# A change to a kernel

A Trainium2 kernel in raw Bass. Each change is traced through the code before it is run; then its result is given, and at the end why.

## The inputs

From the reference program:

~~~python
D_MODEL = 1024
BATCH = 1
SEQ = 256
DEPTH = 2
DEC_BATCH = 8
DEC_SEQ = 4
PAST_LEN = 256
PAGE_SIZE = 128
HEAD_DIM = 64
H_A = 8
H_B = 8
MIX_W_EVEN = (H_A + H_B) * HEAD_DIM
DIL_PATTERNS = ((128, 1), (512, 4), (2048, 16))
WINDOW_MAX = 2048
DIL_Q_BLOCK = 64
SB_Q_BLOCK = 128
SB_BIAS_INIT = -6.0
H_C = 4
DK_C = 128
DV_C = 128
H_D = 16
P_D = 64
N_D = 64
G_D = 4
D_INNER_D = H_D * P_D
CONV_W = 4
CONV_DIM = D_INNER_D + 2 * G_D * N_D
MIX_W_ODD = H_C * DV_C + D_INNER_D
IN_W_ODD = 2 * H_C * DK_C + 2 * H_C * DV_C + D_INNER_D + CONV_DIM + H_D
CHUNK = 64
D_FF = 2816
N_EXPERTS = 8
TOP_K = 2
D_FF_E = 3584
N_EVEN = (DEPTH + 1) // 2
N_ODD = DEPTH // 2
EPS = 1e-6
kernel_name = 'hybrid_dilated_stickbreak_hgrn2_mamba2_step'
~~~

The reference program's inputs, by name, type and shape:

~~~text
x_prompt: float32 [1, 256, 1024]
x_sample: float32 [8, 4, 1024]
cache_win_k: float32 [8, 1, 256, 8, 64]
cache_win_v: float32 [8, 1, 256, 8, 64]
cache_sb_k: float32 [20, 1, 128, 8, 64]
cache_sb_v: float32 [20, 1, 128, 8, 64]
page_table: int32 [8, 2]
state_hgrn: float32 [8, 1, 4, 128, 128]
state_ssm: float32 [8, 1, 16, 64, 64]
state_conv: float32 [8, 1, 3, 1536]
norm_mix_even: float32 [1, 1024]
w_in_even: float32 [1, 1024, 3072]
w_out_even: float32 [1, 1024, 1024]
sb_bias: float32 [1, 8]
norm_ffn_even: float32 [1, 1024]
w1_ffn: float32 [1, 1024, 2816]
w3_ffn: float32 [1, 1024, 2816]
w2_ffn: float32 [1, 2816, 1024]
norm_mix_odd: float32 [1, 1024]
w_in_odd: float32 [1, 1024, 4624]
hgrn_lb_logits: float32 [2, 512]
hgrn_gain: float32 [1, 512]
conv_w: float32 [1, 4, 1536]
conv_b: float32 [1, 1536]
dt_bias: float32 [1, 16]
a_log: float32 [1, 16]
d_skip: float32 [1, 16]
ssm_gain: float32 [1, 1024]
w_out_odd: float32 [1, 1536, 1024]
norm_ffn_odd: float32 [1, 1024]
w_router: float32 [1, 1024, 8]
we1: float32 [1, 8, 1024, 3584]
we3: float32 [1, 8, 1024, 3584]
we2: float32 [1, 8, 3584, 1024]
norm_final: float32 [1024]
~~~

## The kernel

This version passes the check below. Parts that the changes do not touch are left out, as marked.

~~~python
# ... lines 1 to 4 stand in the diff
F32 = mybir.dt.float32
F32R = mybir.dt.float32r
I32 = mybir.dt.int32
ALU = mybir.AluOpType
ACT = mybir.ActivationFunctionType
AX = mybir.AxisListType.X
P = 128
D = 1024
DC = D // P
TP = 256
NB, NT = 8, 4
TS = NB * NT
T = TP + TS
TILES = ((0, P), (P, P), (TP, TS))
# ... lines 19 to 26 left out
HM = 16
NE = 8
FE = 3584
FEC = FE // P
EPS = 1e-6
# ... lines 32 to 35 left out
CAP = 96
GROUP = 32
# ... lines 38 to 44 left out
FIRST_DOWNS = 4
DOWN_SLOTS = 7
IN_ODD_BLOCKS = (6, 7, 8, 9, 1, 0, 3, 4, 5, 2)
DIL_PATTERNS = ((128, 1), (512, 4), (2048, 16))
VEC = {"norm_mix_even": 0, "norm_ffn_even": 8, "norm_mix_odd": 16, "norm_ffn_odd": 24, "norm_final": 32,
# ... lines 50 to 66 left out
    within = p % GROUP - GROUP
# ... lines 68 to 96 left out
    core = {k: np.asarray(v, np.float32) for k, v in c.items()}
# ... lines 98 to 131 left out
    at, out = 0, {}
# ... lines 133 to 136 left out
class Count:
    def __init__(self, sem):
        self.sem, self.total, self.base = sem, 0, 0
    def up(self, by=1):
        self.total += by
        return self.sem, by
    def at(self, n):
        assert self.base + n > 0
        return self.sem, self.base + n
    def all(self):
        return self.sem, self.total
class Kernel:
    def __init__(self, nc, ctx, ins, outs, core, attn):
        self.nc, self.ins, self.outs = nc, ins, outs
        self.ctx = ctx
# ... lines 152 to 154 left out
        self.ps = ctx.enter_context(nc.psum_tensor("ps", [P, 8, 512], F32))
        self.residual = self.sb(ctx, "residual", [P, DC, T])
        self.act = self.sb(ctx, "act", [P, DC, T])
        self.core = self.sb(ctx, "core", [P, self.core_n])
# ... lines 159 to 162 left out
    def sb(self, ctx, name, shape, dt=F32, **side):
        return ctx.enter_context(self.nc.sbuf_tensor(name, shape, dt, **side))
# ... lines 165 to 175 left out
    def count(self, name):
# ... lines 177 to 186 stand in the diff
    def const(self, name):
        a, b = self.core_at[name]
        return self.core[:, a:b]
# ... lines 190 to 192 left out
    def weight_blocks(self):
        i = self.ins
        cols = lambda w, a, n: (w[0].rearrange("(k p) n -> p k n", p=P)[:, :, a:a + n], "cols", n)
        rows = lambda w, a, n: (w[0].rearrange("(k p) n -> p k n", p=P)[:, a:a + n, :], "rows", n)
# ... lines 197 to 211 left out
    def stream(self, sp, upto):
        for n in range(self.issued, min(upto, len(self.blocks))):
            src, how, width = self.blocks[n]
# ... lines 215 to 218 left out
            if how == "pair":
                for w, name in enumerate(("w1_ffn", "w3_ffn")):
                    part = self.ins[name][0].rearrange("(k p) n -> p k n", p=P)[:, :, 256 * src:256 * src + 256]
# ... lines 222 to 229 left out
    def __init__(self, k, gain, parts, rstd, lead=0):
        self.k, self.parts, self.rstd, self.first, self.lead = k, parts, rstd, VEC[gain], lead
        self.rounded, self.rest = k.count("x_rounded"), k.count("x_rest")
        self.squared, self.folded, self.summed = k.count("squared"), k.count("sq"), k.count("sum")
# ... lines 234 to 245 left out
    def square(self, act):
        for n in range(2):
            at = slice(4 * n, 4 * n + 4)
            act.activation(self.k.act[:, at, :], self.k.residual[:, at, :], ACT.Square).then_inc(*self.squared.up())
# ... lines 250 to 302 left out
        at = slice(2 * n, 2 * n + 2)
# ... lines 304 to 309 left out
class GroupNorm:
    def __init__(self, k, x, rs):
        self.k, self.x, self.rs, self.scaled = k, x, rs, k.count("out")
        self.root = k.count("root")
    def roots(self, act, banks):
        for n, bank in enumerate(banks):
            act.activation(self.rs[:, 2 + n, :], self.k.ps[:, bank, 0:T], ACT.Ln, scale=1.0 / 256, bias=EPS).then_inc(*self.root.up())
        for n in range(2):
            act.wait_ge(*self.root.at(n + 1))
            act.activation(self.rs[:, 2 + n, :], self.rs[:, 2 + n, :], ACT.Exp, scale=-0.5).then_inc(*self.root.up())
    def scale(self, dve, j):
        y = self.x[:, j, :]
        if j == 4:
            dve.wait_ge(*self.root.at(4))
        dve.scalar_tensor_tensor(y, y, self.k.vec[:, 52 + j:53 + j], self.rs[:, j // 2, :], ALU.mult, ALU.mult).then_inc(*self.scaled.up())
class Split:
# ... lines 326 to 336 left out
        for h, (n, _, _, _) in enumerate(self.halves):
# ... lines 338 to 352 left out
    def round_hi(self, act, h):
        if h >= len(self.halves):
            return
        n, first, raw, _ = self.halves[h]
# ... lines 357 to 367 left out
    def products(self, pe, out, h, cols, rows, x, first, last, source=None, lo_at=None):
# ... lines 369 to 381 left out
class RouterHead:
    def __init__(self, k, work, early_up):
        self.k, self.early_up = k, early_up
        flat = k.act[:, :, :].rearrange("p c t -> p (c t)")
        self.rows = [flat[:, 0:D], flat[:, D:2 * D]]
        self.wr = flat[:, 2 * D:2 * D + 64].rearrange("p (c e) -> p c e", c=DC)
        self.lg = flat[:, 2 * D + 64:2 * D + 88].rearrange("p (i e) -> p i e", i=3)
        self.chosen = flat[:, 2 * D + 88:2 * D + 112].rearrange("p (i e) -> p i e", i=3)
# ... lines 390 to 397 stand in the diff
        self.wr_in, self.weighted, self.scored, self.turned, self.added, self.step = (k.count(n) for n in (
            "late_in", "weighted", "scored", "turned", "residual_added", "dve_step"))
    def turned_at(self, i, u):
        return self.k.ps[0:TILES[i][1], 1 + 3 * u + i, :]
    def load(self, sp):
        k = self.k
        sp.dma_start(self.wr, k.ins["w_router"][0].rearrange("(c p) e -> p c e", p=P)).then_inc(*self.wr_in.up(16))
        sp.dma_start(self.gain, k.ins["norm_ffn_odd"][0].unsqueeze(0).broadcast_to([P, D])).then_inc(*self.gains_in.up(16))
        sp.dma_start(self.last_gain, k.ins["norm_final"].unsqueeze(0).broadcast_to([P, D])).then_inc(*self.gains_in.up(16))
        for q in range(4):
            src = k.ins["norm_ffn_odd"][0].rearrange("(c q r) -> q c r", q=4, r=GROUP)[q:q + 1]
            sp.dma_start(self.gain_of_quarter[GROUP * q:GROUP * q + GROUP, :].rearrange("p (c r) -> p c r", c=DC), src.broadcast_to([GROUP, DC, GROUP]))\
# ... lines 410 to 420 stand in the diff
        k = self.k
# ... lines 422 to 432 stand in the diff
        for i, (a, n) in enumerate(TILES):
# ... lines 434 to 443 stand in the diff
            self.turn(pe, 0)
            self.turn(pe, 1)
# ... lines 446 to 472 stand in the diff
        def then(ins):
# ... lines 474 to 482 stand in the diff
        then(dve.tensor_tensor(eq[:, :, :, :], other, mine, ALU.is_equal))
        earlier = k.const("earlier_expert").rearrange("p (e f) -> p e f", e=NE).unsqueeze(1).broadcast_to([P, 3, NE, NE])
        then(dve.tensor_tensor(eq[:, :, :, :], eq[:, :, :, :], earlier, ALU.mult))
# ... lines 486 to 493 stand in the diff
    last = len(halves) - 1
    with ExitStack() as s:
# ... lines 496 to 498 left out
        piece = lambda buf, p: buf[:, :, D // PIECES * p:D // PIECES * p + D // PIECES]
        if source:
# ... lines 501 to 507 stand in the diff
                if source:
                    source.store_states(sp)
# ... lines 510 to 515 stand in the diff
                    if h or not norm:
                        sp_.await_hi(pe, h)
                    for m in range(DC):
# ... lines 519 to 525 left out
                        if hidden and h == 0 and m == 2 * ((total - 1) % 4):
                            pe.wait_ge(*hidden.scaled.at(2))
                        if hidden and h == last and m == 0:
                            pe.wait_ge(*hidden.rest.at(1))
# ... lines 530 to 536 left out
            def _(act):
                for h in range(len(halves)):
                    if source and h >= source.made:
                        act.wait_ge(*source.room)
                        act.wait_ge(*norm.scaled.at(2 * (h - source.made) + 2))
                        source.round_pair(act, h)
                    if norm and h == 0:
                        norm.roots(act, source.sum_banks)
                        for p in range(EARLY_PIECES, PIECES):
                            act.copy(piece(sp_.view(sp_.hi, 0), p), piece(halves[0][2], p)).then_inc(*sp_.hi_done.up())
                    elif h >= sp_.made:
                        sp_.round_hi(act, h)
                    if hidden and h == 1:
# ... lines 550 to 557 stand in the diff
                        act.wait_ge(*added.at(m + 1))
                        late.round_chunk(act, m, k.residual[:, m, :])
            @block.vector
            def _(dve):
# ... lines 562 to 582 left out
                for m in range(DC):
                    dve.wait_ge(*half_done.at(last + m + 1))
                    dve.tensor_tensor(k.residual[:, m, :], k.residual[:, m, :], k.ps[:, m, 0:T],
# ... lines 586 to 594 stand in the diff
    return eng.copy(out, in_) if eng.engine == mybir.EngineType.Activation else eng.tensor_copy(out, in_)
def stage_load_qkv(k, qkv, keys, bias, bias8, pages):
# ... lines 597 to 601 left out
    with ExitStack() as s:
        tok = k.sb(s, "tok", [P, 3, D])
        rows = k.sb(s, "rows", [P, P])
        parts = parts_of(k, s, "_qkv", DC)
        rstd = k.sb(s, "rstd_qkv", [P, T])
        const_in, vec_in, x_in, x_late, second_in = (k.count(n) for n in ("const_in", "vec_in", "x_in", "rows_in", "late_in"))
        turned, copied, vec_ready = k.count("turned"), k.count("copied"), k.count("first_ready")
# ... lines 609 to 611 left out
        norm = LateNorm(k, "norm_mix_even", parts, rstd)
        with k.stage() as block:
            sp_.start()
            @block.sync
            def _(sp):
                prompt = ins["x_prompt"][0].rearrange("(t p) d -> p t d", p=P)
                first = ins["w_in_even"][0].rearrange("(k p) n -> p k n", p=P)
# ... lines 619 to 636 left out
                def turn(c):
                    if c >= 6:
                        pe.wait_ge(*copied.at(c - 5))
                        pe.wait_ge(*norm.rest.at(c - 5))
                    for i, (a, n) in enumerate(TILES):
                        mm = pe.transpose(k.ps[:, bank_of(c), a:a + n], tok[0:n, i, P * c:P * c + P], ident[0:n, 0:n])
                    mm.then_inc(*turned.up())
# ... lines 644 to 711 left out
                def keep(c):
                    dve.wait_ge(*norm.rounded.at(c + 1))
                    dve.tensor_copy(k.residual[:, c, :], k.ps[:, bank_of(c), 0:T]).then_inc(*copied.up())
# ... lines 715 to 742 left out
def stage_attention(k, qkv, v_tokens, k_tokens, keys, soft0, prob, x, own, bias, bias8, pages):
# ... lines 744 to 746 left out
    W_S = PAST + TS
# ... lines 748 to 764 left out
        scored, taken, z_ready, exped, shifted, weighed, turned, copied, mixed, out = (k.count(n) for n in (
            "scored", "scores_taken", "z_ready", "exped", "shifted", "weighed", "turned", "copied", "mixed", "mixed_out"))
        copied_late, scaled, summed = k.count("copied_odd"), k.count("scaled"), k.count("summed")
        placed, keys_turned, scored_s, z_ready_s, exped_s, shifted_s, weighed_s, turned_s, copied_s, mixed_s, masked_s, collected_s, out_s = (k.count(n) for n in (
            "placed", "keys_turned", "scored_s", "z_ready_s", "exped_s", "shifted_s", "weighed_s", "turned_s", "copied_s", "mixed_s",
            "masked_s", "collected_s", "out_s"))
        keys_copied = (k.count("keys_copied_act"), k.count("keys_copied_dve"))
        keys_in = [k.count(f"keys_in{b}") for b in range(4)]
        vals_in, pages_in, bias_in, biased, zeroed = (k.count(n) for n in ("vals_in", "pages_in", "bias_in", "row_bias", "zeroed"))
        act_step, dve_step, v_stored = k.count("act_step"), k.count("dve_step"), k.count("stored")
# ... lines 775 to 845 left out
                def turn(i):
                    if i == 0:
                        pe.wait_ge(*weighed.at(1))
                        for eng in range(2):
                            pe.wait_ge(*kv_copied[eng].at(6))
                    if i >= 1:
                        pe.wait_ge(*copied.at(i))
                    if i >= 3:
                        pe.wait_ge(*copied_late.at(sum(steps[n][1] for n in range(i))))
                    if i >= 1:
                        pe.wait_ge(*weighed.at(i + 1))
                    for kt in range(steps[i][1] + 1):
                        for j in range(4):
                            mm = pe.transpose(k.ps[:, 2 + kt, P * j:P * j + P], prob[:, i % 2, j, P * kt:P * kt + P], ident)
                    mm.then_inc(*turned.up())
# ... lines 861 to 999 left out
                def then(ins, sig=dve_step):
                    ins.then_inc(*sig.up())
                    dve.wait_ge(*sig.all())
# ... lines 1003 to 1184 left out
                def then(ins, sig=act_step):
                    ins.then_inc(*sig.up())
                    act.wait_ge(*sig.all())
# ... lines 1188 to 1336 left out
    done, added = k.count("product_done"), k.count("residual_added")
# ... lines 1338 to 1377 left out
    norm.lead = -LAST
class Hidden:
    def __init__(self, k, s, parts, norm):
        self.k, self.parts, self.norm = k, parts, norm
        self.pair = [k.sb(s, f"hidden_pair{n}", [P, 2, T]) for n in range(2)]
        self.done, self.scaled, self.gated, self.made = (k.count(n) for n in ("pair_done", "scaled", "gated", "hidden_made"))
        self.rounded, self.rest, self.before = k.count("rounded"), k.count("rest"), 0
# ... lines 1385 to 1403 left out
    def take(self, dve, m):
        dve.wait_ge(*self.rounded.at(self.nth(m)))
        dve.tensor_tensor(self.parts[1][:, m, :], self.pair[m % 2][:, 1, :], self.parts[0][:, m, :].bitcast(F32), ALU.subtract)\
           .then_inc(*self.rest.up())
def stage_ffn_up(k, norm, weights, hidden):
    first, SUM = 8, 7
# ... lines 1410 to 1470 left out
    hidden.before = FC - 1
Q, F_, V, G, Z, X, DT = 0, 4, 8, 12, 16, 24, 36
# ... lines 1473 to 1476 left out
    first = 25
    done, out = k.count("product_done"), (k.count("even_out"), k.count("odd_out"))
    dt_block, halves, x, rstd, SUM, HELD = IN_ODD_BLOCKS.index(9), in_odd_halves(k), norm.parts, norm.rstd, 6, -norm.lead
# ... lines 1480 to 1485 left out
    lb_max, lb_exp, sigmoids, scaled = (k.count(n) for n in ("lb_max", "lb_exp", "sigmoids", "scaled"))
    old, decay, last = dta["old"], dta["decay"], dta["last"]
    par_in, raw_ready, log_ready, a_ready, dt_done, sums, ended, diffed = (k.count("d_" + n) for n in (
        "par_in", "raw", "log", "a", "dt", "sums", "ended", "diff"))
    act_step, dve_step = k.count("act_step"), k.count("dve_step")
    acum, wend = dta["acum"], dta["wend"]
    f, keep = proj[:, F_:F_ + 4, :], hg["k"]
# ... lines 1493 to 1573 left out
                def then(ins):
                    ins.then_inc(*act_step.up())
                    act.wait_ge(*act_step.all())
# ... lines 1577 to 1633 left out
                def then(ins, sig=dve_step):
                    ins.then_inc(*sig.up())
                    dve.wait_ge(*sig.all())
# ... lines 1637 to 1730 left out
def stage_hgrn(k, proj, hg, mixed_out, dt, dta, par):
    q, v, gate = proj[:, Q:Q + 4, :], proj[:, V:V + 4, :], proj[:, G:G + 4, :]
    k0, q0, decay = hg["k"], hg["q"], dta["decay"]
    dtt, at_s, last = dta["tok"], dta["tok_s"], dta["last"]
# ... lines 1735 to 1738 left out
    dve_step = k.count("dve_step")
    with ExitStack() as s:
# ... lines 1741 to 1788 left out
        SIDE, SUM = (6, 7, 4, 2, 6, 7, 6, 7), (3, 5, 4)
# ... lines 1790 to 1822 left out
                def then(ins, sig=dve_step):
                    ins.then_inc(*sig.up())
                    dve.wait_ge(*sig.all())
# ... lines 1826 to 1911 left out
                def square(n):
                    dst = (prompt_of(sq)[:, 0:512], prompt_of(sq)[:, 512:1024], sample_of(sq))[n]
                    act.wait_ge(*n_["y_dot"].at(n + 1))
                    act.activation(dst, k.ps[:, n, 0:dst.shape[1]], ACT.Square, scale=P ** -0.5).then_inc(*n_["sq"].up())
# ... lines 1916 to 2139 left out
    rows = dta["rows_dram"].ap()[4 * n:4 * n + 4, :].unsqueeze(0).broadcast_to([P, 4, TP])
# ... lines 2141 to 2143 left out
    dtt, at_s, rows, rows_s, ebc = (dta[x] for x in ("tok", "tok_s", "rows", "rows_s", "ebc"))
    first_out = 4
    dve_step = k.count("dve_step")
# ... lines 2147 to 2338 left out
                def then(ins, sig=dve_step):
                    ins.then_inc(*sig.up())
                    dve.wait_ge(*sig.all())
                def score(j):
                    m = dec[j % 4]
                    dve.wait_ge(*n_["exp"].at(j + 1))
                    dve.tensor_tensor(m[:, :, :], m[:, :, :], gm[:, j // 2, :].unsqueeze(1).broadcast_to([P, 2, 384]), ALU.mult)\
                       .then_inc(*n_["scores"].up())
                def take(j):
                    y = mixed_out[:, first_out + j, 0:TP]
                    dve.wait_ge(*n_["y_dot"].at(j + 1))
                    dve.tensor_tensor(y, k.ps[:, 5 + j % 2, 0:TP], proj[:, Z + j, 0:TP], ALU.mult).then_inc(*n_["y_taken"].up())
# ... lines 2351 to 2371 left out
                dve.tensor_tensor(by_skip[:, :, :], k.const("ident").unsqueeze(1).broadcast_to([P, 8, P]),
                                  dta["skip"][:, :].unsqueeze(2).broadcast_to([P, 8, P]), ALU.mult).then_inc(*skip_made.up())
# ... lines 2374 to 2438 left out
                dve.tensor_tensor(mixed_out[:, first_out:first_out + 8, TP:T], ys[:, :, :], proj[:, Z:Z + 8, TP:T], ALU.mult).then_inc(*n_["scaled"].up())
# ... lines 2440 to 2469 left out
                def square(j):
                    act.wait_ge(*n_["y_taken"].at(j + 1))
                    act.activation(dta["sq"][:, j, 0:TP], mixed_out[:, first_out + j, 0:TP], ACT.Square).then_inc(*n_["sq"].up())
# ... lines 2473 to 2526 left out
        source.made, source.room = 2, dta["statep_stored"]
        source.sum_banks = SUM_BANKS[2:]
# ... lines 2529 to 2535 left out
def load_up(k, sp, moe, e, b):
    n, which, c = b // 16, ("we1", "we3")[b // 8 % 2], b % 8
    sp.dma_start(moe["up_ring"][:, c, :], up_block(k, e, n, which, c)).then_inc(k.count(f"up_loaded{c}").sem, 16)
def load_down(k, sp, moe, e, r):
    at = r % DOWN_SLOTS
    dst = moe["down_ring"][:, at, :].rearrange("p (a d) -> p a d", a=2)
    sp.dma_start(dst, down_block(k, e, r)).then_inc(k.count(f"down_loaded{at}").sem, 16)
def gather(k, pool, moe, at):
    xn = moe["xn_dram"].ap().rearrange("t (q n) -> (t q) n", q=4)
# ... lines 2545 to 2551 stand in the diff
    I = ITEMS
    raw, table, pick = (moe[x] for x in ("raw", "table", "pick"))
    lg, chosen, sums = head.lg, head.chosen, head.sums
    with ExitStack() as s:
# ... lines 2556 to 2562 left out
        rows = [head.rows[0], head.rows[1], tail[:, :]]
        first = [tok[0:n, i, :] for i, (_, n) in enumerate(TILES)]
        slots = k.sb(s, "slots", [P, CAP])
        at_first = k.sb(s, "at_first", [P, 3, CAP])
        rstd = k.sb(s, "rstd_tokens", [P, 3])
# ... lines 2568 to 2594 left out
            "down_used", "xg_ready", "pick_ready", "item_gathered", "y_copied", "y_stored"))
        up_loaded = [k.count(f"up_loaded{c}").sem for c in range(UP_SLOTS)]
# ... lines 2597 to 2607 stand in the diff
            n = TILES[i][1]
# ... lines 2609 to 2615 stand in the diff
                def free_up(i, b):
                    sp.wait_ge(up_used, i * UP + (b - UP_SLOTS + 2))
# ... lines 2618 to 2627 left out
                def starts_of_next(i, e, blocks):
                    for b in blocks:
                        free_up(i, UP + b)
                        load_up(k, sp, moe, e, b)
                def expert(i):
# ... lines 2633 to 2642 stand in the diff
                sp.wait_ge(*tabled.at(1))
# ... lines 2644 to 2647 left out
                last = n_before_last(sp)
# ... lines 2649 to 2671 left out
            def _(pool):
# ... lines 2673 to 2678 left out
                last = n_before_last(pool)
                with pool.Fori(0, last) as i:
                    turn, taken = pool.compute_val(i + 1), pool.compute_val(i + 2)
# ... lines 2682 to 2695 left out
            def _(pe):
                def open_item():
                    pe.wait_ge(silu_done, 1)
                    for g in range(3):
# ... lines 2700 to 2704 left out
                        for c in range(2):
                            pe.wait_ge(up_loaded[c], 16)
                            block_of = head.early_up[:, UP_COLS * c:UP_COLS * c + UP_COLS].rearrange("p (q n) -> p q n", q=4)
                            for q in range(4):
                                mm = pe.matmul(k.ps[32 * q:32 * q + 32, g, 0:FW], xg[:, c, g, :], block_of[:, q, :],
                                               start=c == 0, stop=False, skip_group_check=True)
                            if g == 2:
# ... lines 2712 to 2718 stand in the diff
                        open_item()
# ... lines 2720 to 2750 left out
                def find():
# ... lines 2752 to 2756 left out
                    mm.then_inc(*found.up())
# ... lines 2758 to 2762 left out
                def combine():
                    pe.wait_ge(*own_made.at(6))
                    pe.wait_ge(y_copied, last + 1)
                    pe.wait_ge(item_taken, last + 2)
                    for i, (a, n) in enumerate(TILES):
                        if i == 2:
                            pe.wait_ge(*added.at(7))
                        for g in range(3):
                            for q in range(4):
# ... lines 2772 to 2788 stand in the diff
                            mm = pe.matmul(out, at_first[0:n, i, GROUP * g:GROUP * g + GROUP], by_quarter[:, q, :, :],
                                           start=i == 0, stop=i == 2, skip_group_check=True)
                    mm.then_inc(*found.up())
# ... lines 2792 to 2795 left out
                last = n_before_last(pe)
# ... lines 2797 to 2801 left out
            def _(dve):
# ... lines 2803 to 2806 left out
                def then(ins, sig=dve_step):
                    ins.then_inc(*sig.up())
# ... lines 2809 to 2824 stand in the diff
                    ins = dve.transpose(xg[:, :, g, :], raw[:, g, :].rearrange("p (j r) -> p j r", r=GROUP))
                    if g < 2:
                        ins.then_inc(*half_x.up())
                    else:
                        dve.wait_ge(*half_x.at(3))
# ... lines 2830 to 2836 stand in the diff
                then(dve.scalar_tensor_tensor(rank[:, :, :], cum[:, 0:NE].unsqueeze(1).broadcast_to([P, 3, NE]), float(CAP), rank[:, :, :], ALU.mult, ALU.add))
                dve.scalar_tensor_tensor(spot[:, 0, :, :], rank[:, :, :], -FAR, chosen[:, :, :], ALU.add, ALU.mult).then_inc(*dve_step.up())
                then(dve.scalar_tensor_tensor(spot[:, 1, :, :], rank[:, :, :], 1.0, chosen[:, :, :], ALU.add, ALU.mult))
                dve.tensor_reduce(home[:, 0, :], spot[:, 0, :, :], AX, ALU.min).then_inc(*dve_step.up())
# ... lines 2841 to 2846 left out
                dve.tensor_tensor(at_slot[:, :, :, :], n_past[:, :, :].unsqueeze(3).broadcast_to([P, 2, 3, P]), slot, ALU.is_equal)\
                   .then_inc(*dve_step.up())
# ... lines 2849 to 2905 left out
                last = n_before_last(dve)
# ... lines 2907 to 2912 left out
                for j, (_, n) in enumerate(TILES):
                    if j == 0:
                        dve.wait_ge(*vals_in.at(48))
                    dve.scalar_tensor_tensor(rows[j], first[j], moe["gate"][0:n, 0, j:j + 1], rows[j], ALU.mult, ALU.add)\
                       .then_inc(*added.up())
                dve.wait_ge(*added.at(3))
                dve.wait_ge(*rows_in.at(48))
                for j, (_, n) in enumerate(TILES):
                    dve.scalar_tensor_tensor(rows[j], second[j], moe["gate"][0:n, 1, j:j + 1], rows[j], ALU.mult, ALU.add)\
                       .then_inc(*added.up())
                dve.wait_ge(*added.at(6))
                def add_last(j):
                    n = TILES[j][1]
                    by_quarter = rows[j].rearrange("p (q n) -> p q n", q=4)
                    dve.wait_ge(*combined.at(j + 1))
# ... lines 2928 to 2934 stand in the diff
                    dve.wait_ge(*rooted.at(2 * j + 2))
# ... lines 2936 to 2944 left out
                scale(1)
# ... lines 2946 to 2958 stand in the diff
                    act.wait_ge(*xn_made.at(4 * i + 4))
                    act.dma_start(moe["xn_dram"].ap()[a:a + n, :], tok[0:n, i, :]).then_inc(*stored.up(16))
# ... lines 2961 to 2969 left out
                def copy_y(i):
                    act.wait_ge(down_used, i * DOWN + (DOWN + DOWN_SLOTS))
                    act.copy(y[:, 0:2, :], k.ps[:, 6, :].rearrange("p (g d) -> p g d", g=2)).then_inc(y_copied, 1)
                    act.copy(y[:, 2, :], k.ps[:, 7, 0:256]).then_inc(item_taken, 1)
                last = n_before_last(act)
# ... lines 2975 to 2981 left out
                def square(j):
                    n = TILES[j][1]
                    act.wait_ge(*added.at(6 + j + 1))
                    act.activation(first[j], rows[j], ACT.Square, accum_out=stat[0:n, j, 0:1]).then_inc(*squared.up())
# ... lines 2986 to 2997 left out
def program(nc, ins, outs, core, attn):
    with ExitStack() as ctx:
        k = Kernel(nc, ctx, ins, outs, core, attn)
        with ExitStack() as early:
# ... lines 3002 to 3039 left out
            with ExitStack() as s:
# ... lines 3041 to 3047 left out
                dta = {"acum": acum, "wend": wend, "tok": k.sb(s, "dt_tokens", [P, 2, 48]),
                       "skip": k.sb(s, "skip", [P, 8]), "sq": k.act, "tok_s": k.sb(s, "dt_samples", [P, 3, 2, 2]), "rows_in": [],
                       "rows_dram": nc.dram_tensor("decay_rows", [HM, TP], F32), "rows_s_dram": nc.dram_tensor("decay_rows_s", [HM, TS], F32)}
# ... lines 3051 to 3058 left out
                dta["rows"] = k.sb(s, "decay_rows_all", [P, 2, 4, TP])
# ... lines 3060 to 3066 left out
                mixed_out = k.sb(s, "mixed_out", [P, 12, T])
                stage_hgrn(k, proj, hg, mixed_out, dt, dta, par)
                turned.close()
                with ExitStack() as c:
                    parts = parts_of(k, c, "_hgrn_out", 4)
                    source = SplitInput(k, mixed_out, 12, *([p] for p in parts))
                    with ExitStack() as t:
                        weights = weight_parts(k, t, "_out_odd")
                    source.first_hi = weights[0][0][:, :].rearrange("p (a b) -> p a b", a=2)
# ... lines 3076 to 3089 stand in the diff
        'hgrn_gain', 'conv_w', 'conv_b', 'dt_bias', 'a_log', 'd_skip', 'ssm_gain', 'w_out_odd',
        'norm_ffn_odd', 'w_router', 'we1', 'we3', 'we2', 'norm_final']
# ... lines 3092 to 3094 left out
def kernel(**inputs):
# ... lines 3096 to 3100 left out
    core, attn = shape_constants()
# ... lines 3102 to 3109 left out
    for i, shape in enumerate(_OUTS):
        outs.append(nc.dram_tensor(f"out_{i}_dram", shape, F32, kind="ExternalOutput").ap())
# ... lines 3112 to 3114 left out
~~~

## The check

Each version is built for the chip and then run in the instruction-level simulator with its race detector on. The run must end, and the outputs must be finite and agree with the reference within bounds. A version can fail by a data race, a semaphore race, a deadlock, NaN or inf, wrong values, a read of memory that it has not written, or a refusal by the build. The simulator fills memory that was never written with NaN and refuses most reads of bytes that still belong to an earlier tile.

## Change 1, to the kernel above

~~~diff
--- before.py
+++ after.py
@@ -1,4 +1,4 @@
-from contextlib import ExitStack
+from contextlib import ExitStack, nullcontext
 import concourse.bass as bass
 import numpy as np
 from concourse import mybir
@@ -177,10 +177,10 @@
         if name not in self.counts:
             self.counts[name] = Count(self.ctx.enter_context(self.nc.semaphore(name)))
         return self.counts[name]
-    def stage(self, **how):
+    def stage(self, within=None):
         for c in self.counts.values():
             c.base = c.total
-        return self.nc.Block(**how)
+        return nullcontext(within) if within else self.nc.Block()
     def warm(self, pe, bank, times):
         for _ in range(times):
             pe.matmul(self.ps[:, bank, 0:T], self.const("ident"), self.ones_wide[:, :], start=True, stop=True)
@@ -390,8 +390,10 @@
         self.sums = flat[:, 2 * D + 112:2 * D + 118].rearrange("p (u i) -> p u i", u=2)
         self.gt, self.eq = (work[:, 192 * n:192 * n + 192].rearrange("p (i e f) -> p i e f", i=3, e=NE) for n in range(2))
         self.junk = [work[:, n:n + 512] for n in (512, 1024, 1536)]
-        self.squared, self.kept = k.count("squared"), k.count("copied")
-        self.gain, self.gains_in = k.const("head_pair"), k.count("x_in")
+        self.turned_here = []
+        self.part = work[0:NE, 0:T]
+        self.squared, self.gain, self.gains_in = k.count("squared"), k.const("head_pair"), k.count("x_in")
+        self.part_scored, self.part_kept, self.kept, self.chose = (k.count(x) for x in ("scored_s", "copied_s", "keys_copied_dve", "weighed_s"))
         at = k.core_at["ssd_past"][0]
         self.last_gain = k.core[:, at:at + D]
         self.gain_of_quarter = k.core[:, at + D:at + D + 256]
@@ -410,11 +412,12 @@
               .then_inc(*self.gains_in.up(16))
         for c in range(EARLY_UP):
             sp.dma_start(self.early_up[:, UP_COLS * c:UP_COLS * c + UP_COLS], up_block(k, slice(0, 1), 0, "we1", c)).then_inc(k.count(f"up_loaded{c}").sem, 16)
-        sp.wait_ge(*self.gains_in.at(96))
+        self.gains_here = self.gains_in.at(96)
     def weigh(self, dve):
         gain = self.k.vec[:, VEC["norm_ffn_odd"]:VEC["norm_ffn_odd"] + DC].unsqueeze(2).broadcast_to([P, DC, NE])
         dve.memset(self.sums, 0.0).then_inc(*self.step.up())
         dve.memset(self.lg, 0.0).then_inc(*self.step.up())
+        self.sums_clear = self.step.all()
         dve.wait_ge(*self.wr_in.at(16))
         dve.tensor_tensor(self.wr, self.wr, gain, ALU.mult).then_inc(*self.weighted.up())
     def score(self, pe, c):
@@ -422,11 +425,20 @@
         if c == 0:
             pe.wait_ge(*self.weighted.at(1))
         pe.wait_ge(*self.added.at(c + 1))
+        mm = pe.matmul(k.ps[0:NE, 0, 0:T], self.wr[:, c, :], k.residual[:, c, :], start=c == 0, stop=c == DC - 2)
+        if c == DC - 2:
+            mm.then_inc(*self.part_scored.up())
+            self.part_here = self.part_scored.all()
+    def finish_scores(self, pe):
+        k = self.k
+        pe.wait_ge(*self.part_kept.at(1))
+        pe.wait_ge(*self.added.at(DC))
         for i, (a, n) in enumerate(TILES):
-            mm = pe.matmul(k.ps[0:n, 0, NE * i:NE * i + NE], k.residual[:, c, a:a + n], self.wr[:, c, :],
-                           start=c == 0 and i == 0, stop=c == DC - 1, skip_group_check=True)
-        if c == DC - 1:
-            mm.then_inc(*self.scored.up())
+            out = k.ps[0:n, 0, T + NE * i:T + NE * i + NE]
+            pe.matmul(out, self.part[:, a:a + n], k.const("ident")[0:NE, 0:NE], start=i == 0, stop=False, skip_group_check=True)
+            mm = pe.matmul(out, k.residual[:, DC - 1, a:a + n], self.wr[:, DC - 1, :], start=False, stop=True, skip_group_check=True)
+        mm.then_inc(*self.scored.up())
+        self.scores_here = self.scored.all()
     def turn(self, pe, c):
         k = self.k
         pe.wait_ge(*self.added.at(max(c, 3 if c < 4 else 6) + 1))
@@ -434,10 +446,13 @@
             mm = pe.transpose(self.turned_at(i, c // 4)[:, P * (c % 4):P * (c % 4) + P], k.residual[:, c, a:a + n], k.const("ident"))
         if c % 4 == 3:
             mm.then_inc(*self.turned.up())
+            self.turned_here.append(self.turned.all())
     def follow(self, pe, m):
-        if m == 4:
+        if m == 2:
             self.score(pe, 0)
+        elif m == 3:
             self.score(pe, 1)
+        elif m == 4:
             self.score(pe, 2)
         elif m == 5:
             self.score(pe, 3)
@@ -446,27 +461,30 @@
         elif m == 6:
             self.score(pe, 4)
             self.turn(pe, 2)
+            self.turn(pe, 3)
+        elif m == 7:
             self.score(pe, 5)
-        elif m == 7:
-            self.turn(pe, 3)
             self.score(pe, 6)
-            self.score(pe, 7)
-            for c in range(4, DC):
+            for c in range(4, DC - 1):
                 self.turn(pe, c)
-            self.k.warm(pe, 7, 2)
-    def take(self, act):
-        act.wait_ge(*self.step.at(1))
-        for nth, (i, u) in enumerate(((2, 0), (0, 0), (1, 0), (0, 1), (1, 1), (2, 1))):
-            n = TILES[i][1]
-            act.wait_ge(*self.turned.at(u + 1))
-            if u == 0 and i < 2:
-                act.wait_ge(*self.kept.at(i + 1))
-            if nth >= 3:
-                act.wait_ge(*self.squared.at(nth - 2))
-            act.activation(self.junk[nth % 3][0:n, :], self.turned_at(i, u), ACT.Square, accum_out=self.sums[0:n, u, i:i + 1]).then_inc(*self.squared.up())
+            self.finish_scores(pe)
+            self.turn(pe, DC - 1)
+            self.k.warm(pe, 7, 5)
+    def square(self, act, u):
+        if u == 0:
+            act.wait_ge(*self.sums_clear)
+        for i, (_, n) in enumerate(TILES):
+            act.wait_ge(*self.turned_here[u])
+            if u:
+                act.wait_ge(*self.squared.at(i + 1))
+            act.activation(self.junk[i][0:n, :], self.turned_at(i, u), ACT.Square, accum_out=self.sums[0:n, u, i:i + 1]).then_inc(*self.squared.up())
+    def keep_part(self, dve):
+        dve.wait_ge(*self.part_here)
+        dve.tensor_copy(self.part, self.k.ps[0:NE, 0, 0:T]).then_inc(*self.part_kept.up())
     def keep(self, dve):
-        dve.wait_ge(*self.turned.at(1))
+        dve.wait_ge(*self.turned_here[0])
         for i in range(2):
+            dve.wait_ge(*self.squared.at(i + 1))
             dve.tensor_copy(self.rows[i][:, 0:512], self.turned_at(i, 0)).then_inc(*self.kept.up())
     def choose(self, dve):
         k, lg, gt, eq, chosen = self.k, self.lg, self.gt, self.eq, self.chosen
@@ -474,9 +492,9 @@
             ins.then_inc(*self.step.up())
             dve.wait_ge(*self.step.all())
         dve.wait_ge(*self.step.all())
-        dve.wait_ge(*self.scored.at(1))
-        dve.tensor_copy(lg[0:TS, 2, :], k.ps[0:TS, 0, 16:24]).then_inc(*self.step.up())
-        then(dve.tensor_copy(lg[:, 0:2, :], k.ps[:, 0, 0:16].rearrange("p (i e) -> p i e", i=2)))
+        dve.wait_ge(*self.scores_here)
+        dve.tensor_copy(lg[0:TS, 2, :], k.ps[0:TS, 0, T + 16:T + 24]).then_inc(*self.step.up())
+        then(dve.tensor_copy(lg[:, 0:2, :], k.ps[:, 0, T:T + 16].rearrange("p (i e) -> p i e", i=2)))
         other = lg[:, :, :].unsqueeze(2).broadcast_to([P, 3, NE, NE])
         mine = lg[:, :, :].unsqueeze(3).broadcast_to([P, 3, NE, NE])
         dve.tensor_tensor(gt[:, :, :, :], other, mine, ALU.is_gt).then_inc(*self.step.up())
@@ -486,8 +504,8 @@
         then(dve.tensor_tensor(gt[:, :, :, :], gt[:, :, :, :], eq[:, :, :, :], ALU.add))
         then(dve.tensor_reduce(chosen[:, :, :], gt[:, :, :, :], AX, ALU.add))
         valid = k.const("valid").rearrange("p (i e) -> p i e", i=3)
-        then(dve.scalar_tensor_tensor(chosen[:, :, :], chosen[:, :, :], 2.0, valid, ALU.is_lt, ALU.mult))
-def gemm_rows(k, tag, first, total, x, source=None, norm=None, head=None, weights=None, hidden=None, late=None):
+        dve.scalar_tensor_tensor(chosen[:, :, :], chosen[:, :, :], 2.0, valid, ALU.is_lt, ALU.mult).then_inc(*self.chose.up())
+def gemm_rows(k, tag, first, total, x, source=None, norm=None, head=None, weights=None, hidden=None, late=None, within=None):
     half_done, added = k.count("row_half_done"), k.count("residual_added")
     nblocks, PIECES = -(-total // 4), 4
     halves = row_halves(k, first, total)
@@ -501,7 +519,7 @@
             for part, rest_of_x in zip(source.parts, parts_of(k, s, tag, total - 2 * source.made)):
                 part.bufs.append(rest_of_x)
             x = source.parts
-        with k.stage() as block:
+        with k.stage(within) as block:
             sp_.start()
             @block.sync
             def _(sp):
@@ -510,6 +528,7 @@
                 k.stream(sp, first + nblocks + EARLY_SLOTS)
                 if head:
                     head.load(sp)
+                    head.all_read = half_done.at(last + DC)
             @block.tensor
             def _(pe):
                 for h in range(len(halves)):
@@ -550,8 +569,6 @@
                         hidden.gate(act, total - 1)
                         hidden.round(act, total - 1)
                         act.preload_act_table_set(LOG_EXP)
-                if head:
-                    head.take(act)
                 if late:
                     sp_.round_hi(act, last + 1)
                     for m in range(in_time):
@@ -586,9 +603,6 @@
                                       ALU.add).then_inc(*added.up())
                     if late and 1 <= m <= in_time:
                         late.take_chunk(dve, m - 1, k.residual[:, m - 1, :])
-                if head:
-                    head.keep(dve)
-                    head.choose(dve)
         if late:
             late.lead = -in_time
 def copy(eng, out, in_):
@@ -2545,7 +2559,7 @@
     for g in range(3):
         pool.indirect_dma_start(moe["raw"][:, g, :], None, xn, bass.IndirectOffsetOnAxis(at[:, g:g + 1], 0))\
             .then_inc(k.count("item_gathered").sem, 16)
-def stage_experts(k, moe, head):
+def stage_experts(k, moe, head, within):
     UP, DOWN = 32, 14
     JN = UP_COLS // P
     FW = UP_COLS // 4
@@ -2597,11 +2611,11 @@
         down_loaded = [k.count(f"down_loaded{c}").sem for c in range(DOWN_SLOTS)]
         vals_in, rows_in, added, squared, ready, rooted, done, stored = (k.count(x) for x in (
             "vals_in", "rows_in", "residual_added", "squared", "mean", "root", "normed", "stored"))
-        summed, copied, averaged, inverted, exp_in, exped, ranked, counted, slotted, found = (k.count(x) for x in (
-            "summed", "copied", "scaled", "weighed", "diff", "exped", "ranked", "past_placed", "slotted", "found"))
+        copied, averaged, inverted, exp_in, exped, ranked, counted, slotted, found = (k.count(x) for x in (
+            "copied", "scaled", "weighed", "diff", "exped", "ranked", "past_placed", "slotted", "found"))
         half_x, tabled, xn_made, dve_step = (k.count(x) for x in ("placed", "taps", "tokens_copied", "dve_step"))
         cleared, zeros_in, diagonal, spread, own_made, combined = (k.count(x) for x in (
-            "zeroed", "kv_stored", "turned_s", "mixed_s", "masked_s", "mixed"))
+            "zeroed", "keys_in0", "turned_s", "mixed_s", "masked_s", "mixed"))
         def n_before_last(eng):
             return eng.value_load(table[0:1, ITEMS + 1:ITEMS + 2], min_val=NE - 1, max_val=MAX_ITEMS - 1)
         def homes_of(i):
@@ -2609,7 +2623,8 @@
             at = k.ps[:, 6, 256 * i:256 * i + 256] if i < 2 else k.ps[:, 7, 512 - 2 * TS:512]
             return at.rearrange("p (u t) -> p u t", u=2)
         both_of = k.ps[:, 6, :].rearrange("p (i u t) -> p u i t", i=2, u=2)
-        with k.stage() as block:
+        ranks = k.ps[:, 7, T:T + 24].rearrange("p (i e) -> p i e", i=3)
+        with k.stage(within) as block:
             xn_in = stored.at(48)
             @block.sync
             def _(sp):
@@ -2633,10 +2648,13 @@
                     return bass.ds(sp.value_load(table[0:1, bass.ds(i, 1)], min_val=0, max_val=NE - 1), 1)
                 late = range(DOWN_SLOTS, DOWN)
                 e = slice(0, 1)
+                sp.wait_ge(*head.all_read)
+                for r in range(FIRST_DOWNS):
+                    load_down(k, sp, moe, e, r)
+                sp.wait_ge(*head.chose.at(1))
+                sp.wait_ge(*head.squared.at(6))
                 for b in range(EARLY_UP, UP_SLOTS):
                     load_up(k, sp, moe, e, b)
-                for r in range(FIRST_DOWNS):
-                    load_down(k, sp, moe, e, r)
                 ups(0, e, range(UP_SLOTS, UP))
                 for r in range(FIRST_DOWNS, DOWN_SLOTS):
                     load_down(k, sp, moe, e, r)
@@ -2712,7 +2730,7 @@
                                 mm.then_inc(up_used, 1)
                 def count():
                     for i in range(3):
-                        mm = pe.matmul(k.ps[:, 7, 32:32 + NE], k.const("ones"), chosen[:, i, :], start=i == 0, stop=i == 2)
+                        mm = pe.matmul(k.ps[:, 7, T + 32:T + 32 + NE], k.const("ones"), chosen[:, i, :], start=i == 0, stop=i == 2)
                     mm.then_inc(*counted.up())
                 def item(i, opening=False):
                     if opening:
@@ -2772,17 +2790,16 @@
                                 mm = pe.matmul(k.ps[0:n, 4 * (i % 2) + q, 0:256], own[32 * q:32 * q + 32, g, a:a + n], y[32 * q:32 * q + 32, g, :],
                                                start=g == 0, stop=g == 2)
                         mm.then_inc(*combined.up())
-                for i in range(3):
-                    for e in range(i + 1):
-                        mm = pe.matmul(k.ps[:, 1, NE * i:NE * i + NE], k.const("ones") if e < i else k.const("before"), chosen[:, e, :],
-                                       start=e == 0, stop=e == i)
-                mm.then_inc(*ranked.up())
-                k.warm(pe, 2, 2)
+                pe.wait_ge(*head.chose.at(1))
+                pe.matmul(ranks[:, :, :], k.const("before"), chosen[:, :, :], start=True, stop=False, skip_group_check=True)
+                pe.matmul(ranks[:, 1:3, :], k.const("ones"), chosen[:, 0:1, :].broadcast_to([P, 2, NE]), start=False, stop=False, skip_group_check=True)
+                pe.matmul(ranks[:, 2, :], k.const("ones"), chosen[:, 1, :], start=False, stop=True, skip_group_check=True).then_inc(*ranked.up())
+                k.warm(pe, 1, 2)
                 pe.wait_ge(*slotted.at(3))
                 for g in range(3):
                     for i, (_, n) in enumerate(TILES):
-                        if g == 0 and i != 1:
-                            pe.wait_ge(*copied.at(3 + i // 2))
+                        if g == 0:
+                            pe.wait_ge(*(head.kept.at(3), copied.at(2), copied.at(3))[i])
                         by_quarter = rows[i][0:n, :].rearrange("p (c q r) -> p q c r", c=DC, q=4)
                         for q in range(4):
                             out = k.ps[32 * q:32 * q + 32, (0, 2, 3)[g], 0:256].rearrange("p (c r) -> p c r", c=DC)
@@ -2809,16 +2826,22 @@
                     dve.wait_ge(*sig.all())
                 dve.memset(cum[:, 0:1], 0.0).then_inc(*dve_step.up())
                 ones = k.ones_wide[:, 0:CAP]
-                then(dve.tensor_tensor_scan(slots[:, :], ones, ones, 0.0, ALU.mult, ALU.add))
+                dve.tensor_tensor_scan(slots[:, :], ones, ones, 0.0, ALU.mult, ALU.add).then_inc(*dve_step.up())
+                head.keep_part(dve)
+                head.keep(dve)
+                head.choose(dve)
+                dve.wait_ge(*head.squared.at(6))
                 then(dve.tensor_tensor(rstd[:, :], sums[:, 0, :], sums[:, 1, :], ALU.add))
-                then(dve.tensor_scalar(rstd[:, :], rstd[:, :], 1.0 / D, EPS, ALU.mult, ALU.add), averaged)
+                dve.tensor_scalar(rstd[:, :], rstd[:, :], 1.0 / D, EPS, ALU.mult, ALU.add).then_inc(*averaged.up())
+                dve.wait_ge(*head.turned_here[1])
+                dve.tensor_copy(rows[0][:, 512:D], head.turned_at(0, 1)).then_inc(*head.kept.up())
                 dve.wait_ge(*ranked.at(1))
-                ranks = k.ps[:, 1, 0:24].rearrange("p (i e) -> p i e", i=3)
                 then(dve.scalar_tensor_tensor(spot0[:, :], ranks[:, :, 0], 1.0, chosen[:, :, 0], ALU.add, ALU.mult))
                 dve.wait_ge(*inverted.at(2))
                 for i in range(3):
                     dve.tensor_scalar(at_first[:, i, :], slots[:, :], spot0[:, i:i + 1], rstd[:, i:i + 1], ALU.is_equal, ALU.mult)                       .then_inc(*slotted.up())
                 dve.tensor_copy(rank[:, :, :], ranks).then_inc(*half_x.up())
+                dve.wait_ge(*head.gains_here)
                 for g in range(3):
                     dve.wait_ge(*found.at(g + 1))
                     then(dve.tensor_tensor(raw[:, g, :], k.ps[:, (0, 2, 3)[g], 0:256], head.gain_of_quarter, ALU.mult))
@@ -2830,7 +2853,7 @@
                         ins.then_inc(xg_ready, 1)
                 dve.memset(y[:, :, :], 0.0).then_inc(*cleared.up())
                 dve.wait_ge(*counted.at(1))
-                count = k.ps[:, 7, 32:32 + NE]
+                count = k.ps[:, 7, T + 32:T + 32 + NE]
                 then(dve.tensor_scalar(cnt[:, :], count, float(CAP), 1.0, ALU.is_gt, ALU.add))
                 then(dve.scalar_tensor_tensor(cnt[:, :], count, 2.0 * CAP, cnt[:, :], ALU.is_gt, ALU.add))
                 then(dve.tensor_tensor_scan(cum[:, 1:NE + 1], k.ones_wide[:, 0:NE], cnt[:, :], 0.0, ALU.mult, ALU.add))
@@ -2928,7 +2951,7 @@
                     dve.tensor_tensor(by_quarter, k.ps[0:n, 4 * (j % 2):4 * (j % 2) + 4, 0:256], by_quarter, ALU.add).then_inc(*added.up())
                 def mean(j):
                     n = TILES[j][1]
-                    dve.wait_ge(*squared.at(j + 1))
+                    dve.wait_ge(*squared.at(6 + j + 1))
                     dve.tensor_scalar(stat[0:n, j, 0:1], stat[0:n, j, 0:1], 1.0 / D, EPS, ALU.mult, ALU.add).then_inc(*ready.up())
                 def scale(j):
                     n = TILES[j][1]
@@ -2946,13 +2969,15 @@
                 scale(2)
             @block.scalar
             def _(act):
+                head.square(act, 0)
                 act.copy(tail[:, 0:512], head.turned_at(2, 0)).then_inc(*copied.up())
+                head.square(act, 1)
+                act.copy(rows[1][:, 512:D], head.turned_at(1, 1)).then_inc(*copied.up())
                 act.wait_ge(*averaged.at(1))
                 act.activation(rstd[:, :], rstd[:, :], ACT.Ln).then_inc(*inverted.up())
                 act.wait_ge(*inverted.at(1))
                 act.activation(rstd[:, :], rstd[:, :], ACT.Exp, scale=-0.5).then_inc(*inverted.up())
-                for i in range(3):
-                    act.copy(rows[i][:, 512:D], head.turned_at(i, 1)).then_inc(*copied.up())
+                act.copy(rows[2][:, 512:D], head.turned_at(2, 1)).then_inc(*copied.up())
                 act.wait_ge(*exp_in.at(1))
                 act.activation(gate[:, :, :], gate[:, :, :], ACT.Exp).then_inc(*exped.up())
                 for i, (a, n) in enumerate(TILES):
@@ -3076,14 +3101,15 @@
                     stage_ssd(k, proj, xc, dta, mixed_out, source)
                     k.sb(c, "room_for_weights", [P, 2 * SLOT])
                     head = RouterHead(k, dta["rows"][:, :, :, :].rearrange("p a b t -> p (a b t)"), flat)
-                    gemm_rows(k, "_out_odd", 35, 12, None, source, GroupNorm(k, mixed_out[:, 4:12, :], k.act[:, 0:4, :]), head, weights)
+                    last_block = ctx.enter_context(k.stage())
+                    gemm_rows(k, "_out_odd", 35, 12, None, source, GroupNorm(k, mixed_out[:, 4:12, :], k.act[:, 0:4, :]), head, weights, within=last_block)
         with ExitStack() as s:
             moe = {"raw": k.sb(s, "item_raw", [P, 3, 256]),
                    "pick": k.sb(s, "item_pick", [P, GROUPS], I32),
                    "pick_now": k.sb(s, "item_pick_now", [P, 3], I32), "home": k.sb(s, "item_home", [P, GROUPS], I32), "home_now": k.sb(s, "item_home_now", [P, 3], I32),
                    "gate": k.sb(s, "token_gate", [P, 2, 3]), "table": k.sb(s, "item_table", [1, ITEMS + 2], I32),
                    "xn_dram": nc.dram_tensor("xn_rows", [T, D], F32), "y_dram": nc.dram_tensor("y_rows", [2 * T + CAP, D], F32)}
-            stage_experts(k, moe, head)
+            stage_experts(k, moe, head, last_block)
 _INS = ['x_prompt', 'x_sample', 'cache_win_k', 'cache_win_v', 'cache_sb_k', 'cache_sb_v', 'page_table',
         'state_hgrn', 'state_ssm', 'state_conv', 'norm_mix_even', 'w_in_even', 'w_out_even', 'sb_bias',
         'norm_ffn_even', 'w1_ffn', 'w3_ffn', 'w2_ffn', 'norm_mix_odd', 'w_in_odd', 'hgrn_lb_logits',
~~~

### Trace

1. The hunks in order.
- Import: `nullcontext` is added.
- `stage(within)`: rebases all counts, then returns either the given block or a new one.
- RouterHead init: `part = work[0:NE, 0:T]`, `turned_here`, and new counts on "scored_s", "copied_s", "keys_copied_dve", "weighed_s".
- `load`: the SP wait on 96 becomes the recorded `gains_here`. `weigh`: records `sums_clear`.
- `score`: now transposed, into bank 0 rows 0:8, cols 0:288, chunks 0 to 6. `finish_scores`: turns that back and adds chunk 7 into bank 0 cols 288:312.
- `follow`: reordered. `take` becomes `square`; `keep_part` is new; `keep` waits on squares; `choose` reads cols T.. and ends with `chose`.
- `gemm_rows`: takes `within`, records `all_read`, and no longer calls take, keep and choose.
- `stage_experts`: runs them instead. Ranks move from bank 1 to bank 7 cols 288:312, count to bank 7 cols 320:328, the warm-up to bank 1; `summed` goes; `zeros_in` moves to "keys_in0"; SP gets three new waits; `mean` waits 6 higher.
- `program`: one Block spans both stages.

2. Do counts survive the merged block? `c.base = c.total` runs before the `return` on every call, so a second `stage(within)` still rebases. "residual_added" gets 8 ups in the gemm; `added.at(3)` in the experts is therefore base+8+3 and cannot be met early. Values crossing the boundary are kept as absolute pairs: `turned_here`, `part_here`, `scores_here`, `sums_clear`, `gains_here`, `all_read`. `part_kept.at(1)` is waited under the gemm's base and raised afterwards; no raise lies between, so it means the same number. This relies on each body being traced at its decorator, as the recorded values also need; the Trainium skill does not say how a Block traces.

3. Do two engines raise one semaphore without a barrier? "copied" was DVE's in the head and ACT's in the experts; the head now uses "keys_copied_dve". "dve_step" and "residual_added" are DVE's in both, "squared" is ACT's only. `squared` reaches 6 from the head, and `squared.at(6 + j + 1)` follows that. The move off "kv_stored" fits the same concern, but its raising lines are unseen. No collision appears in print.

4. PE's order by hand. m=2: score 0 waits added 1, which DVE raises after product 0. m=3: score 1. m=4: score 2. m=5: score 3, turns 0 and 1 (wait added 4). m=6: score 4, turns 2 and 3. m=7: scores 5 and 6, turns 4 to 6 (added 7), then `finish_scores`, turn 7, warm. Each wait needs only products already issued. `finish_scores` waits `part_kept`; DVE reaches `keep_part` after add 7, a memset and a scan. `keep` then needs squared 1 and 2, which need turned 1, already past. `choose` needs `scored`, which needs only `part_kept` and added 8. squared 6 needs turn 7, which PE issues without waiting on `chose`. No cycle.

5. Are the scores right? `wr[:, c, :]` as stationary with residual moving gives [8, 288]. `part[:, a:a+n]` with an 8x8 identity gives [n, 8], and chunk 7 is added. The first start covers 128 partitions, so bank 0's bits clear in all four quadrants; i=1 and i=2 without start overwrite in their own columns and then accumulate. The Trainium skill's PSUM page states that rule. The columns 288:296, 296:304, 304:312 match `T:T + 16` and `T + 16:T + 24`. The old partial scores are already copied out when the bits are cleared.

6. `part` overlaps `gt` and `eq` (work cols 0:384). DVE writes `gt` only after `scores_here`, raised by the last matmul of `finish_scores`, later than PE's reads of `part`. `junk` starts at col 512; its second use waits `squared.at(i + 1)`. Closed.

7. Bank sharing. Bank 1: ACT squares it, DVE copies after squared 1, PE warms it after `chose`. Bank 2: likewise after squared 2. Bank 3: squared, then copied to `tail`; the find into bank 3 comes after `copied.at(2)`. Bank 4: DVE copies after squared 6. Banks 5 and 6 are ACT's alone. Bank 7: warm follows added 8. None meets another engine.

8. Ranks. The first matmul gives before·chosen for all three tiles; the second adds ones·chosen0 to tiles 1 and 2; the third adds ones·chosen1 to tile 2. That equals the old nested loop. The zero-step moving operand [P,2,8] fits the output [P,2,8].

9. Does `count()` now hit bank 7 while DVE still reads `ranks` there? `tensor_copy(rank, ranks)` comes after `slotted`, so PE's slotted wait does not cover it. The xg raises come later, and `half_x.at(3)` covers that copy. Whether `count()` is called after PE has waited on `xg_ready` is in lines left out. Its definition beside `item`, after `open_item`, leaves that possible. Open, not shown as a fault.

10. Same-engine reads on DVE. `chosen` is next read after `ranked.at(1)`, which PE raises after `chose`. `cum` and `slots` are covered by `self.step.all()` in `choose`, the same semaphore. `rstd` is read after `inverted.at(2)`. `gain_of_quarter` follows `gains_here`: six loads of 16 make 96. rows[0] is complete at kept 3; rows[1] by kept 2 plus copied 2; tail by copied 3. All closed.

11. SBUF reuse without the barrier. The experts' tensors take space the gemm released. The down loads wait `all_read`, the last product; the up loads wait `chose` and squared 6, so `work` is finished. DVE's `cum` and `slots` follow add 7, which waited on the last product. ACT's `tail[:, 0:512]` is weaker: it follows `turned_here[0]`, raised at m=6, before PE's m=7 products. If `tail` lay on a weight or input part those products read, that would be a race. The allocation lines are left out, and so is Pool's opening.

12. Weighing. Counts, waits, values and banks close in print. The riskiest new accesses are ACT's `tail` copy and `count()` in bank 7, both resting on unseen lines; the `tail` copy is partly held back by `act.wait_ge(*self.turned_here[u])`. The engine-by-engine renaming and the extra SP waits cover the other crossings. The forecast is a pass, with a data race as the likeliest failure.

Verdict before the run: it passes the check (chance of passing: 63 in 100).

### Result

The version passed the check. It also gave the right result on a Trainium2 chip.

## Why change 1 passed

A near version failed with a data race:

~~~text
PsumBankConflict: PSUM bank conflict (core 0): DVE READ(ps) and the earlier Activation READ(ps) both use PSUM bank 1, partitions 0-31, and nothing orders them: the earlier instruction is Activation instruction #464 and engine DVE is only synchronized with Activation instructions through #463.
Prior Instruction I-15619 : ACT Activation wait:S[turned]>=17 out=[dt.float32@decay_rows_all_set+512:[[2048, 128], [1, 512]], dt.float32@act_set+2160:[[2304, 128], [1, 1]]] in=[dt.float32@ps_set+512:[[4096, 128], [1, 512]], 0, 1, 0] func=ActivationFunctionType.Square  update:S[squared]++1
[cut]
~~~

From that version to this one:

~~~diff
--- before.py
+++ after.py
@@ -485,4 +485,5 @@
         dve.wait_ge(*self.turned_here[0])
         for i in range(2):
+            dve.wait_ge(*self.squared.at(i + 1))
             dve.tensor_copy(self.rows[i][:, 0:512], self.turned_at(i, 0)).then_inc(*self.kept.up())
     def choose(self, dve):
@@ -2794,5 +2795,5 @@
                 pe.matmul(ranks[:, 1:3, :], k.const("ones"), chosen[:, 0:1, :].broadcast_to([P, 2, NE]), start=False, stop=False, skip_group_check=True)
                 pe.matmul(ranks[:, 2, :], k.const("ones"), chosen[:, 1, :], start=False, stop=True, skip_group_check=True).then_inc(*ranked.up())
-                k.warm(pe, 7, 2)
+                k.warm(pe, 1, 2)
                 pe.wait_ge(*slotted.at(3))
                 for g in range(3):
@@ -2951,5 +2952,5 @@
                 def mean(j):
                     n = TILES[j][1]
-                    dve.wait_ge(*squared.at(j + 1))
+                    dve.wait_ge(*squared.at(6 + j + 1))
                     dve.tensor_scalar(stat[0:n, j, 0:1], stat[0:n, j, 0:1], 1.0 / D, EPS, ALU.mult, ALU.add).then_inc(*ready.up())
                 def scale(j):
~~~

The place that the near version broke is PSUM bank 1, where the head leaves transposed rows for two engines. In `square(act, 0)` ScalarE squares `self.turned_at(i, 0)`, which for i = 0 and 1 lies in banks 1 and 2; in `keep` VectorE copies the same regions into `self.rows[i][:, 0:512]`. Both engines wait for `turned_here[0]`, and without more neither waits for the other's read, so they can read one bank together.

The near version lacked `dve.wait_ge(*self.squared.at(i + 1))`. Its message names a DVE READ of bank 1, partitions 0-31, against the earlier Activation `Square` that reads `ps_set+512`, 512 wide, and raises `squared`. The DVE instruction itself is not printed, but the next DVE read of bank 1 in the printed code is `keep`'s first copy. With the added line, the copy of tile i follows the square of tile i, because the squares raise `squared` in tile order and that square brings it to i + 1.

That reads against reads collide is the message's rule and the PSUM page's too, which says every pairing of two different engines on one bank and quadrant raises the error.

The other two differing lines have no run of their own. `mean` now waits for `squared.at(6 + j + 1)`, since six head squares come first under the same base; `at(j + 1)` would already be met by them (not run alone). The warm-up's move from bank 7, where `ranks` lies, to bank 1 is likewise not run alone.

The trace in hindsight. The forecast was right. Step 7 decided it: bank 1 "ACT squares it, DVE copies after squared 1", and bank 2 likewise, which is the pair in the near version's message. Step 3's note that the head's six squares precede `squared.at(6 + j + 1)` also holds.

Step 7's "Bank 7: warm follows added 8" is right for the head's warm-up: `finish_scores` waits `added.at(DC)` before it.



Steps 9 and 11 rested on left-out lines: where `count()` is called, and where `tail` was allocated. The pass shows that the simulator's race detector found neither a conflict in bank 7 nor a race on `tail`; the chip run gave the right result but does not prove the order. Step 2's reliance on tracing at the decorator is likewise only consistent with the pass.

To carry over. When a barrier between two stages is removed and two engines read the same PSUM bank after one shared wait, check that one engine also waits for the other's completion, since two reads of one bank and quadrant collide; and recount every wait on a semaphore whose raises now fall under the same base.
